# A change to a kernel

A Trainium2 kernel in raw Bass. Each change is traced through the code before it is run; then its result is given, and at the end why.

## The inputs

From the reference program:

~~~python
D_MODEL = 1024
BATCH = 1
SEQ = 512
DEPTH = 2
N_MIXERS = 2
D_FF = 2816
NORM_EPS = 1e-6
CHUNK = 64
HG_DK = 128
HG_HEADS = D_MODEL // HG_DK
HG_DV = D_MODEL // HG_HEADS
HG_IN = 4 * D_MODEL
N_HG_LAYERS = (DEPTH + 1) // 2
GD_QK_HEADS = 8
GD_V_HEADS = 16
GD_DK = 128
GD_DV = 128
GD_KEY = GD_QK_HEADS * GD_DK
GD_VAL = GD_V_HEADS * GD_DV
GD_QKV = 2 * GD_KEY + GD_VAL
GD_CONV = 4
GD_IN = GD_QKV + GD_VAL + 2 * GD_V_HEADS
N_GD_LAYERS = DEPTH // 2
kernel_name = "hgrn2_gdn_macaron_sandwich_trunk"
_drawn_inputs = setup_inputs
def setup_inputs(seed: int = 0) -> dict:
    key = jax.random.key(seed)
    ks = jax.random.split(key, 16)
    def nrm(k, shape, scale):
        return jax.random.normal(k, shape, jnp.float32) * scale
    dt = jnp.exp(jax.random.uniform(ks[13], (N_GD_LAYERS, GD_V_HEADS), jnp.float32,
                                    minval=math.log(1e-3), maxval=math.log(1e-1)))
    return {
        "x": nrm(ks[0], (BATCH, SEQ, D_MODEL), 1.0),
        "norm_gains": 1.0 + nrm(ks[1], (DEPTH, 6, D_MODEL), 0.02),
        "ffn1_w_in": nrm(ks[2], (DEPTH, D_MODEL, 2 * D_FF), D_MODEL ** -0.5),
        "ffn1_w_out": nrm(ks[3], (DEPTH, D_FF, D_MODEL), D_FF ** -0.5),
        "ffn2_w_in": nrm(ks[4], (DEPTH, D_MODEL, 2 * D_FF), D_MODEL ** -0.5),
        "ffn2_w_out": nrm(ks[5], (DEPTH, D_FF, D_MODEL), D_FF ** -0.5),
        "hg_w_in": nrm(ks[6], (N_HG_LAYERS, D_MODEL, HG_IN), D_MODEL ** -0.5),
        "hg_lower_bounds": 1.0 + nrm(ks[7], (N_HG_LAYERS, HG_HEADS * HG_DK), 0.1),
        "hg_norm_gain": 1.0 + nrm(ks[8], (N_HG_LAYERS, HG_DV), 0.02),
        "hg_w_out": nrm(ks[9], (N_HG_LAYERS, HG_HEADS * HG_DV, D_MODEL), D_MODEL ** -0.5),
        "gd_w_in": nrm(ks[10], (N_GD_LAYERS, D_MODEL, GD_IN), D_MODEL ** -0.5),
        "gd_conv_w": nrm(ks[11], (N_GD_LAYERS, GD_CONV, GD_QKV), GD_CONV ** -0.5),
        "gd_a_log": jnp.log(jax.random.uniform(ks[12], (N_GD_LAYERS, GD_V_HEADS), jnp.float32,
                                                minval=1.0, maxval=16.0)),
        "gd_dt_bias": dt + jnp.log(-jnp.expm1(-dt)),
        "gd_norm_gain": 1.0 + nrm(ks[14], (N_GD_LAYERS, GD_DV), 0.02),
        "gd_w_out": nrm(ks[15], (N_GD_LAYERS, GD_VAL, D_MODEL), GD_VAL ** -0.5),
    }
def setup_inputs(seed=0):
    import zlib
    import numpy as np
    out = dict(_drawn_inputs(seed))
    spreads = {}
    factors = {}
    for name, (base, spread) in spreads.items():
        noise = np.random.default_rng([zlib.crc32(name.encode()), seed]).standard_normal(out[name].shape)
        drawn = base * np.exp(spread * noise) if base else spread * noise
        out[name] = __import__('jax').numpy.asarray(drawn.astype(out[name].dtype))
    for name, factor in factors.items():
        out[name] = (out[name] * factor).astype(out[name].dtype)
    return out
~~~

## The kernel

This version passes the check below. Parts that the changes do not touch are left out, as marked.

~~~python
import concourse.bass as bass
from concourse import mybir
from contextlib import ExitStack
P = 128
TOK = 512
D = 1024
KD = D // P
FF = 2816
KF = FF // P
# ... lines 10 to 15 stand in the diff
GROUPS = 8
VH = 16
TAPS = 4
# ... lines 19 to 21 left out
TILES = 2 * NT
# ... lines 23 to 26 left out
CUTS = {"ffn": [0, 6, 12, 17, 22], "hg": [0, 8], "gd": [0, 8, 16]}
def trunk(nc, A, out, kinds=("ffn", "hg", "ffn", "ffn", "gd", "ffn")):
# ... lines 29 to 33 left out
    IN_UNITS = {"ffn": 2 * KF, "hg": 4 * HEADS, "gd": 1 + 6 * GROUPS}
# ... lines 35 to 42 left out
    with ctx:
        def sb(name, shape, dt=f32):
            return ctx.enter_context(nc.sbuf_tensor(name, shape, dt))
        def sem(name):
            return ctx.enter_context(nc.semaphore(name))
        x = sb("resid", [P, KD, TOK])
        h_hi = sb("h_hi", [P, KD, TOK], f32r)
        with nc.sbuf_tensor("m", [P, KD, TOK], f32) as m:
            pass
        h_lo = sb("h_lo", [P, KD, TOK], f32r)
        raw = sb("raw", [P, RING, UNIT])
        w_hi = sb("w_hi", [P, RING, UNIT], f32r)
        w_lo = sb("w_lo", [P, RING, UNIT], f32r)
# ... lines 56 to 65 stand in the diff
        ident = sb("ident", [P, P])
        upper = sb("upper", [P, P])
        with ExitStack() as region:
            def part(name, shape, dt=f32):
                return region.enter_context(nc.sbuf_tensor(name, shape, dt))
            act_hi = part("act_hi", [P, KF, TOK], f32r)
            act_lo = part("act_lo", [P, KF, TOK], f32r)
        with ExitStack() as region:
            def part(name, shape, dt=f32):
                return region.enter_context(nc.sbuf_tensor(name, shape, dt))
            o_hi = part("o_hi", [P, HEADS, TOK], f32r)
# ... lines 77 to 85 stand in the diff
            state = part("state", [P, NCH - 1, P])
            scan_keep = part("scan_keep", [P, TOK])
            causal = part("causal", [P, P])
            bound = part("bound", [P, HEADS])
            bound_rest = part("bound_rest", [P, HEADS])
            bound_tmp = part("bound_tmp", [P, 3, HEADS])
            hg_gain = part("hg_gain", [P, 1])
        with ExitStack() as region:
            def part(name, shape, dt=f32):
                return region.enter_context(nc.sbuf_tensor(name, shape, dt))
            with nc.sbuf_tensor("go_lo", [P, VH, TOK], f32r) as go_lo:
                pass
            gd_o = part("gd_o", [P, VH, TOK])
            with ExitStack() as inner:
                go_hi = inner.enter_context(nc.sbuf_tensor("go_hi", [P, EARLY, TOK], f32r))
            at = part("at", [P, TILES, P])
# ... lines 102 to 121 left out
            block_mask = part("block_mask", [P, 4])
            half_mask = part("half_mask", [P, 2])
# ... lines 124 to 129 stand in the diff
        ab_in, ab_exp = flat(attn)[0:AB, 0:TOK], flat(attn)[0:AB, TOK:2 * TOK]
        keep_rows, g_step = flat(at)[0:AB, 0:TOK], flat(at)[0:AB, TOK:2 * TOK]
# ... lines 132 to 142 left out
        bank = [ctx.enter_context(nc.psum_tensor(f"bank{i}", [P, TOK], f32)) for i in range(2)]
        four_banks = ctx.enter_context(nc.psum_tensor("bank", [P, 4 * TOK], f32))
# ... lines 145 to 148 left out
        lo_split = sem("lo_split")
# ... lines 150 to 152 left out
        const_made = sem("const_made")
# ... lines 154 to 232 left out
        vn_ready = sem("vn_ready")
        s_made = sem("s_made")
# ... lines 235 to 240 stand in the diff
        og_normed = sem("og_normed")
        og_ready = sem("og_ready")
# ... lines 243 to 265 left out
        q_scaled = sem("q_scaled")
# ... lines 267 to 270 left out
        g_scaled = sem("g_scaled")
        g_silu = sem("g_silu")
        scores_made = sem("scores_made")
        probs_ready = sem("probs_ready")
        ds_made = sem("ds_made")
# ... lines 276 to 281 stand in the diff
        o_normed = sem("o_normed")
        o_gated = sem("o_gated")
        o_hi_ready = sem("o_hi_ready")
        o_ready = sem("o_ready")
# ... lines 286 to 289 left out
        SKEW = KD - RING
# ... lines 291 to 346 left out
        def _(sp):
# ... lines 348 to 352 left out
            sp.wait_ge(lo_split, KD)
            def load(u, src, n=UNIT):
                if u[0] >= RING or not isinstance(u[1], int):
                    wait(sp, lo_split, count(u) - RING + 1 + SKEW)
                sp.dma_start(raw[:, u[0] % RING, 0:n], src).then_inc(raw_loaded[u[0] % RING], 16)
            def ffn(s):
                u0 = first_unit[s]
# ... lines 360 to 394 left out
            def deltanet(s):
                u0 = first_unit[s]
# ... lines 397 to 432 left out
        def _(act):
            def split(u):
# ... lines 435 to 437 left out
                nc.scalar.activation(w_hi[:, u[0] % RING, :], raw[:, u[0] % RING, :], ACT.Copy).then_inc(hi_split, 1)
# ... lines 439 to 446 left out
            def pre(s):
                for c in range(KD):
                    if s == 0:
                        cols = slice(c * P, (c + 1) * P)
                        act.wait_ge(first_loaded[c], 32)
                        nc.scalar.activation(w_hi[:, :, cols], raw[:, :, cols], ACT.Copy).then_inc(hi_split, 1)
                        act.wait_ge(const_loaded, N_CONST)
                        act.wait_ge(const_made, 3)
                    else:
                        act.wait_ge(x_ready, KD * (s - 1) + c + 1)
                    nc.scalar.activation(h_hi[:, c, :], x[:, c, :], ACT.Copy, scale=pre_gain(s, c)).then_inc(h_hi_ready, 1)
# ... lines 458 to 465 left out
            def ffn(s):
                u0 = first_unit[s]
                n0 = ffn_no[s] * KF
                def pair(u, n, par, first=False):
# ... lines 470 to 478 left out
                    nc.scalar.activation(act_hi[:, bass.ds(n, 1), :].rearrange("p a n -> p (a n)"), prod, ACT.Copy).then_inc(act_hi_ready, 1)
# ... lines 480 to 485 left out
            def out_tiles(s):
# ... lines 487 to 489 left out
                def four(i, last=False):
                    for t in range(max(tiles, 2)):
# ... lines 492 to 501 left out
                        nc.scalar.activation(m[:, bass.ds(c, 1), :].rearrange("p a n -> p (a n)"), bank[t % 2][:], ACT.Copy).then_inc(m_copied, 1)
# ... lines 503 to 511 left out
            def hgrn2(s):
                u0 = first_unit[s]
                act.wait_ge(hg_const, 4)
                nc.scalar.activation(bound_tmp[:, 2, :], bound_tmp[:, 1, :], ACT.Exp).then_inc(hg_const, 1)
                def step(j, gemm, chain):
                    u = (u0, 4 * j) if not isinstance(j, int) else (u0 + 4 * j, 0)
                    if chain:
                        act.wait_ge(v_transposed, j)
                        nc.scalar.activation(v_tok[:].rearrange("p t v -> p (t v)"), bank[2][:], ACT.Copy).then_inc(v_copied, 1)
# ... lines 521 to 537 left out
                        nc.scalar.activation(e_end[:], b_end[:], ACT.Exp).then_inc(end_ready, 1)
                        split(ahead(u, 5))
# ... lines 540 to 545 stand in the diff
                        act.wait_ge(o_summed, j)
                        wait(act, o_normed, j - 1)
                        nc.scalar.activation(o_rms[:], bank[3][:], ACT.Ln, bias=eps[:, 0:1], scale=1.0 / P).then_inc(o_logged, 1)
                        act.wait_ge(o_logged, j)
                        nc.scalar.activation(o_rms[:], o_rms[:], ACT.Exp, scale=-0.5).then_inc(o_root, 1)
                        act.wait_ge(o_gated, j)
                        nc.scalar.activation(o_hi[:, bass.ds(j - 1, 1), :].rearrange("p a n -> p (a n)"), o_fm[:], ACT.Copy).then_inc(o_hi_ready, 1)
                    if gemm:
                        act.wait_ge(q_scaled, j + 1)
                        nc.scalar.activation(q_act[:], q_in[:], ACT.Silu).then_inc(q_silu, 1)
                        split(ahead(u, 7))
                        act.wait_ge(g_scaled, j + 1)
                        nc.scalar.activation(g_act[:], g_in[:], ACT.Silu).then_inc(g_silu, 1)
# ... lines 559 to 564 left out
            def deltanet(s):
                u0 = first_unit[s]
                def copy(dst, src, scale=1.0):
                    return nc.scalar.activation(dst, src, ACT.Copy, scale=scale)
# ... lines 569 to 617 left out
                def keys_by_token(n):
                    act.wait_ge(k_trans, n + 1)
                    wait(act, s_made, 6 * n)
                    copy(kt[:], bank[4][:]).then_inc(kt_ready, 1)
                def values_by_token(n, e):
                    act.wait_ge(v_trans, 2 * n + e + 1)
                    wait(act, r_made, 6 * n)
                    copy(vt[:, e, :, :], bank[5 + e][:].rearrange("p (t v) -> p t v", v=P)).then_inc(vt_ready, 1)
                def gammas(n):
                    for e in range(2):
                        act.wait_ge(d_made, 2 * n + e + 1)
                        gamma = attn[:, e * NT:(e + 1) * NT, :]
                        nc.scalar.activation(gamma, gamma, ACT.Exp).then_inc(gam_ready, 1)
# ... lines 631 to 633 left out
                def evict_p5(n):
                    act.wait_ge(p5_made, n + 1)
                    copy(prod5[32:64, :, :], by_tile(3, SUB)[32:64, 0:TILES, :], -1.0)
                    copy(prod5[96:128, :, :], by_tile(3, SUB)[96:128, 0:TILES, :], -1.0).then_inc(p5_ready, 1)
                def evict_t5(n):
                    act.wait_ge(t5_made, n + 1)
                    copy(half_6[32:64, :, 0:32], by_tile(4, SUB)[32:64, 0:TILES, :]).then_inc(t5_ready, 1)
                def evict_u5(n):
                    act.wait_ge(u5_made, n + 1)
                    copy(inv_t[0:32, :, 32:64], by_tile(5, SUB)[0:32, 0:TILES, :])
                    copy(inv_t[64:96, :, 96:128], by_tile(5, SUB)[64:96, 0:TILES, :]).then_inc(u5_ready, 1)
                def evict_p6(n):
                    act.wait_ge(p6_made, n + 1)
                    copy(half_6[64:128, :, :], by_tile(6 if n else 2, CH)[64:128, :, :], -1.0).then_inc(p6_ready, 1)
                def evict_u6(n):
                    act.wait_ge(u6_made, n + 1)
                    copy(inv_t[0:CH, :, CH:P], by_tile(3, CH)[0:CH, :, :]).then_inc(u6_ready, 1)
                def new_value(g, t):
                    for e in range(2):
# ... lines 653 to 655 left out
                        copy(v_new[:, e, :], bank[5 + e][:, 0:P]).then_inc(vn_ready, 1)
                def out_square(g):
                    for e in range(2):
# ... lines 659 to 664 stand in the diff
                        nc.scalar.activation(y[:, e, :], bank[5 + e][:], ACT.Ln, bias=eps[:, 0:1], scale=1.0 / P).then_inc(on_logged, 1)
                    for e in range(2):
                        act.wait_ge(on_logged, 2 * g + e + 1)
                        nc.scalar.activation(y[:, e, :], y[:, e, :], ACT.Exp, scale=-0.5).then_inc(on_root, 1)
                def step(j):
# ... lines 670 to 690 left out
                    new_value(g, 3)
                    query_silu(j)
# ... lines 693 to 700 stand in the diff
                    row_gammas(j)
                    part_of(n0 + 5)
# ... lines 703 to 724 left out
                def head_high(i):
                    k = head_order[i]
                    act.wait_ge(og_ready, 2 * (k % KD) + k // KD + 1)
                    if i >= EARLY:
                        act.wait_ge(unit_used, u0 + z_unit(GROUPS - 1, 1) + 1)
                    copy(Highs()[:, k, :], gd_o[:, k, :]).then_inc(go_split, 1)
# ... lines 731 to 763 left out
                nc.scalar.activation(ab_exp, ab_exp, ACT.Ln, bias=ones[0:AB, 0:1]).then_inc(ab_act, 1)
# ... lines 765 to 813 left out
        def _(dve):
# ... lines 815 to 841 left out
            def ffn(s):
                u0 = first_unit[s]
                n0 = ffn_no[s] * KF
                def pair(u, n, b, first=False):
# ... lines 846 to 858 left out
                    nc.vector.tensor_tensor(act_lo[:, bass.ds(n, 1), :].rearrange("p a n -> p (a n)"), prod,
                                            act_hi[:, bass.ds(n, 1), :].rearrange("p a n -> p (a n)").bitcast(f32), ALU.subtract).then_inc(act_ready, 1)
# ... lines 861 to 877 left out
            def hgrn2(s):
                TT = nc.vector.tensor_tensor
                u0 = first_unit[s]
                dve.wait_ge(hg_loaded, N_HG)
                TT(bound_tmp[:, 1, :], bound_tmp[:, 0, :], bound_tmp[:, 0, :], ALU.subtract).then_inc(hg_const, 1)
# ... lines 883 to 889 left out
                TT(bound_tmp[:, 0, :], bound_tmp[:, 1, :], bound_tmp[:, 2, :], ALU.mult).then_inc(hg_const, 1)
                dve.wait_ge(hg_const, 7)
                TT(bound[:], bound_tmp[:, 0, :], bound_tmp[:, 0, :], ALU.subtract).then_inc(hg_const, 1)
# ... lines 893 to 902 left out
                def step(j, gemm, chain):
                    u = (u0, 4 * j) if not isinstance(j, int) else (u0 + 4 * j, 0)
                    tb = (0, 1, 0, 1) if chain else (0, 1, 2, 3)
                    TT = nc.vector.tensor_tensor
# ... lines 907 to 910 left out
                    if gemm:
# ... lines 912 to 916 left out
                        TT(f_in[:], bank[tb[0]][:], r, ALU.mult).then_inc(f_scaled, 1)
# ... lines 918 to 930 left out
                    if gemm:
# ... lines 932 to 942 left out
                        TT(by_chunk(b_mid), by_chunk(b), by_chunk(b)[:, :, CH // 2:CH // 2 + 1].to_broadcast([P, NCH, CH]), ALU.subtract).then_inc(b_centered, 1)
                        wait(dve, end_ready, j)
                        TT(by_chunk(b_end), by_chunk(b)[:, :, CH - 1:CH].to_broadcast([P, NCH, CH]), by_chunk(b), ALU.subtract).then_inc(b_ended, 1)
                        dve.wait_ge(unit_used, count(u) + 2)
                        wait(dve, v_transposed, j)
                        TT(v_fm[:], bank[tb[1]][:], r, ALU.mult).then_inc(i_scaled, 1)
# ... lines 949 to 954 stand in the diff
                        wait(dve, o_gated, j - 1)
                        nc.vector.scalar_tensor_tensor(out=osq[:], in0=bank[2][:], scalar=hg_gain[:], in1=o_rms[:], op0=ALU.mult, op1=ALU.mult).then_inc(o_normed, 1)
                        dve.wait_ge(o_normed, j)
                        wait(dve, o_ready, j - 1)
                        dve.wait_ge(g_silu, j)
                        TT(o_fm[:], osq[:], g_act[:], ALU.mult).then_inc(o_gated, 1)
                    if gemm:
                        dve.wait_ge(unit_used, count(u) + 3)
                        wait(dve, q_silu, j)
                        TT(q_in[:], bank[tb[2]][:], r, ALU.mult).then_inc(q_scaled, 1)
                    if chain:
                        dve.wait_ge(o_hi_ready, j)
                        TT(o_lo[:, bass.ds(j - 1, 1), :].rearrange("p a n -> p (a n)"), o_fm[:],
                           o_hi[:, bass.ds(j - 1, 1), :].rearrange("p a n -> p (a n)").bitcast(f32), ALU.subtract).then_inc(o_ready, 1)
                    if gemm:
                        dve.wait_ge(q_silu, j + 1)
                        TT(q_cen[:], q_act[:], e_pos[:], ALU.mult).then_inc(q_cen_ready, 1)
# ... lines 972 to 974 left out
                        TT(g_in[:], bank[tb[3]][:], r, ALU.mult).then_inc(g_scaled, 1)
# ... lines 976 to 981 left out
            def deltanet(s):
                TT = nc.vector.tensor_tensor
# ... lines 984 to 986 left out
                u0 = first_unit[s]
# ... lines 988 to 991 left out
                def drain(n, c):
                    dve.wait_ge(unit_used, u0 + n + 1)
                    wait(dve, conv_mac, 4 * c)
                    TT(pre[:, TAPS - 1:TAPS - 1 + TOK], bank[unit_bank(n)][:], r, ALU.mult).then_inc(drained, 1)
# ... lines 996 to 1018 left out
                def gate_out(g, e):
                    n = z_unit(g, e)
                    dve.wait_ge(unit_used, u0 + n + 1)
                    wait(dve, og_ready, 2 * (g - 1) + e + 1)
                    TT(z_a[:, e, :], bank[unit_bank(n)][:], r, ALU.mult).then_inc(drained, 1)
                def key_norm(i):
                    dve.wait_ge(k_root, i + 1)
                    TT(gd_o[:, i, :], gd_o[:, i, :], k_root_tile[:, i, :] if i < 4 else late_root(i), ALU.mult).then_inc(kn_ready, 1)
# ... lines 1027 to 1044 left out
                def substitute(cols):
                    for c in cols:
# ... lines 1047 to 1055 left out
                        TT(below, below, part, ALU.add).then_inc(lane_sub, 1)
# ... lines 1057 to 1073 left out
                def decayed_keys(n):
                    if n:
                        dve.wait_ge(kk_made, n)
                    for e in range(2):
                        dve.wait_ge(gam_ready, 2 * n + e + 1)
                        TT(at[:, tiles(e), :], attn[:, tiles(e), :], by_tile(3 if n else 2, P), ALU.mult).then_inc(at_ready, 1)
# ... lines 1080 to 1082 left out
                def probs_out(n):
                    dve.wait_ge(qk_made, n + 1)
                    for e in range(2):
                        TT(attn[:, tiles(e), :], attn[:, tiles(e), :], by_tile(7, P), ALU.mult).then_inc(pt_ready, 1)
# ... lines 1087 to 1098 left out
                def memory(g, t):
                    for e in range(2):
# ... lines 1101 to 1103 left out
                            TS(mem[:, e, 1, :], bank[3 + e][:, 0:P], 1.0, None, ALU.mult).then_inc(mem_ready, 1)
                        else:
# ... lines 1106 to 1111 stand in the diff
                        STT(out=y[:, e, :], in0=bank[(7, 2)[e]][:], scalar=gd_gain[:], in1=y[:, e, :],
                            op0=ALU.mult, op1=ALU.mult).then_inc(og_normed, 1)
                def out_gate(g, e):
                    dve.wait_ge(og_normed, 2 * g + e + 1)
                    dve.wait_ge(z_silu, 2 * g + e + 1)
                    TT(gd_o[:, place(g, e), :], y[:, e, :], z_a[:, e, :], ALU.mult).then_inc(og_ready, 1)
                def step(j):
# ... lines 1119 to 1161 left out
                    query(j, (1,))
                    lo(n0 + 4)
# ... lines 1164 to 1169 stand in the diff
                    decayed_keys(j)
                    if g == 0:
# ... lines 1172 to 1187 left out
                def head_low(i):
                    k = head_order[i]
                    dve.wait_ge(go_split, i + 1)
                    TT(Lows()[:, k, :], gd_o[:, k, :], Highs()[:, k, :].bitcast(f32), ALU.subtract).then_inc(go_ready, 1)
                def last_step(j):
# ... lines 1193 to 1211 left out
                    residual(g, 3)
                    lo(n0 + 4)
# ... lines 1214 to 1219 stand in the diff
                    out_gate(g, 0)
                    out_gate(g, 1)
# ... lines 1222 to 1229 left out
                dve.wait_ge(unit_used, u0 + 1)
                TT(ab_in, bank[0][0:AB, :], rms[0:AB, 0, :], ALU.mult).then_inc(drained, 1)
# ... lines 1232 to 1245 left out
                STT(out=g_row_tile[0:VH, :], in0=ab_in[0:VH, :], scalar=0.0, in1=ab_exp[0:VH, :], op0=ALU.min, op1=ALU.subtract).then_inc(ab_dve, 1)
# ... lines 1247 to 1254 left out
                TT(tab[:, 5, :, :], src[:, :, 0:VH], tab[:, 0, :, :], ALU.subtract).then_inc(ab_dve, 1)
# ... lines 1256 to 1261 left out
                TT(tab[:, 3, :, :], bank[3][:, 0:NT * VH].rearrange("p (t h) -> p t h", h=VH), tab[:, 0, :, :], ALU.subtract).then_inc(ab_dve, 1)
                dve.wait_ge(ab_dve, 11)
                TT(tab[:, 3, :, :], tab[:, 3, :, :], tab[:, 2, :, :], ALU.add).then_inc(ab_dve, 1)
# ... lines 1265 to 1292 left out
                dve.wait_ge(ab_act, 7)
                for j in range(1, GROUPS):
# ... lines 1295 to 1300 stand in the diff
            nc.vector.tensor_scalar(half_gains[:], gains[:], 0.5, None, ALU.mult).then_inc(const_made, 1)
            dve.wait_ge(const_made, 3)
            for c in range(KD):
                cols = slice(c * P, (c + 1) * P)
                dve.wait_ge(hi_split, c + 1)
                nc.vector.tensor_tensor(w_lo[:, :, cols], raw[:, :, cols], w_hi[:, :, cols].bitcast(f32), ALU.subtract).then_inc(lo_split, 1)
                low(0, c)
            for s, kind in enumerate(kinds):
                {"ffn": ffn, "hg": hgrn2, "gd": deltanet}[kind](s)
                boundary(s + 1)
        @block.gpsimd
        def _(pool):
            def total(q, c, par, first=False):
                pool.wait_ge(sq_done, KD * q + c + 1)
                if first:
# ... lines 1316 to 1337 left out
            def hgrn2(s):
                def head(j):
# ... lines 1340 to 1342 left out
                    nc.gpsimd.tensor_tensor(k_end[:], key[:], e_end[:], ALU.mult).then_inc(k_end_ready, 1)
                    pool.wait_ge(q_silu, j + 1)
                    wait(pool, o_made, j)
                    nc.gpsimd.tensor_tensor(q_int[:], q_act[:], e_all[:], ALU.mult).then_inc(q_int_ready, 1)
# ... lines 1347 to 1349 left out
            def deltanet(s):
# ... lines 1351 to 1365 left out
                TTp(lane_w[:], lane_g[:, 0, :, :], lane_g[:, 1, :, :], ALU.subtract).then_inc(lane_w_ready, 1)
                pool.wait_ge(lane_w_ready, 1)
                for x in range(2):
                    TTp(lane_n[x], lane_g[:, 0, x, :].unsqueeze(2).to_broadcast([P, SUB, SUB]),
                        lane_w[:, x, :].unsqueeze(1).to_broadcast([P, SUB, SUB]), ALU.subtract).then_inc(lane_diff, 1)
# ... lines 1371 to 1436 left out
        def _(pe):
            PASSES = ((0, 0), (0, 1), (1, 0))
            def sum_partitions(q):
# ... lines 1440 to 1443 left out
                nc.tensor.matmul(bank[4][:], ones[:], sq[:, POOLED % 2, :], start=False, stop=True).then_inc(sum_ready, 1)
            def blocks(dst, u, cols, moving, ks, first, last):
                r = u[0] % RING
                for n, k in enumerate(ks):
                    for wl, ml in PASSES:
                        w = (w_hi, w_lo)[wl][:, r, (cols + n) * P:(cols + n + 1) * P]
                        ins = nc.tensor.matmul(dst, w, moving[ml][:, k, :],
                                               start=first and n == 0 and (wl, ml) == (0, 0),
                                               stop=last and n == len(ks) - 1 and wl == 1)
                return ins
            def head_start(s):
                u0 = first_unit[s]
                if s:
                    pe.wait_ge(lo_split, u0 + RING + SKEW)
                for k in range(KD):
                    if s == 0:
                        pe.wait_ge(lo_split, k + 1)
# ... lines 1461 to 1467 left out
            def ffn(s):
                u0 = first_unit[s]
                n0 = ffn_no[s] * KF
                head_start(s)
                def four(i, banks):
                    for q in range(RING):
                        u = (u0 + q, 4 * i) if not isinstance(i, int) else (u0 + 4 * i + q, 0)
                        pe.wait_ge(lo_split, count(u) + 1 + SKEW)
                        if banks[q] < 5:
                            pe.wait_ge((gate_scaled, up_scaled)[q % 2], n0 + 2 * i + q // 2 - 1)
                        blocks(bank[banks[q]][:], u, 0, (h_hi, h_lo), range(KD), True, True).then_inc(unit_used, 1)
                four(1, (5, 6, 2, 3))
                with pe.Fori(2, 2 * KF // RING) as i:
                    four(i, (0, 1, 2, 3))
                def ready(k):
# ... lines 1483 to 1489 stand in the diff
                v0 = first_unit[s] + IN_UNITS[kinds[s]]
                def four(i, peeled=False):
                    for t in range(max(tiles, 2)):
                        if peeled and t == 0 and first_tile:
                            first_tile()
                            continue
                        c = tiles * i + t
                        if not peeled or t >= 2:
                            pe.wait_ge(m_copied, KD * s + c - 1)
                        for q in range(n_u):
# ... lines 1500 to 1506 stand in the diff
                            else:
                                ins = blocks(bank[t % 2][:], u, 0, moving, range(cuts[q], cuts[q + 1]), q == 0, q == n_u - 1)
                            ins.then_inc(unit_used, 1)
                step = max(tiles, 2) // tiles
                four(0, True)
                with pe.Fori(step, KD // tiles, step) as i:
                    four(i)
                sum_partitions(2 * s + 1)
            def hgrn2(s):
                u0 = first_unit[s]
                MM = nc.tensor.matmul
                head_start(s)
                def step(j, gemm, chain):
# ... lines 1520 to 1529 stand in the diff
                            pe.wait_ge(lo_split, count(u) + 1 + SKEW)
                            pe.wait_ge(free[t], j + (t >= 2))
                        ins = blocks(bank[t % 2][:], u, 2 * p, (h_hi, h_lo), [2 * p, 2 * p + 1], p == 0, p == 3)
# ... lines 1533 to 1539 stand in the diff
                        pe.wait_ge(ident_made, 4)
                        pe.wait_ge(i_scaled, j)
                        pe.wait_ge(q_scaled, j)
# ... lines 1543 to 1546 left out
                    piece()
                    if chain:
# ... lines 1549 to 1551 left out
                        for t in range(NT):
                            ins = MM(bank[5][:, t * P:(t + 1) * P], k_cen[:, t * P:(t + 1) * P],
# ... lines 1554 to 1560 stand in the diff
                        ins.then_inc(k_transposed, 1)
                    piece()
                    piece()
                    if chain:
# ... lines 1565 to 1567 left out
                        for n in range(NCH - 1):
                            r0 = n % 2 * CH
                            ins = MM(bank[6 + n % 2][:, n // 2 * P:(n // 2 + 1) * P], k_tok[r0:r0 + CH, n // 2, :],
                                     v_tok[r0:r0 + CH, n // 2, :], start=True, stop=True)
                        ins.then_inc(ds_made, 1)
                    for _ in range(4):
                        piece()
                    if chain:
# ... lines 1576 to 1578 left out
                        for t in range(NT):
                            MM(bank[2][:, t * P:(t + 1) * P], v_tok[:, t, :], probs[:, t, :], start=True, stop=False)
                            for n in (2 * t, 2 * t + 1):
                                if n:
# ... lines 1583 to 1593 stand in the diff
                step(1, True, True)
                with pe.Fori(2, HEADS) as j:
                    step(j, True, True)
# ... lines 1597 to 1603 stand in the diff
                u0 = first_unit[s]
                free_at = {4: 1, 5: 2, 6: 5, 7: 6, 9: 7, 10: 8}
                def chunk(b, t):
                    return bank[b][:, t * P:(t + 1) * P]
                def unit(n, parts):
                    if parts[0] == 0:
                        pe.wait_ge(lo_split, u0 + n + 1 + SKEW)
# ... lines 1611 to 1614 left out
                    for p in parts:
                        for x in range(4 * p, 4 * p + 4):
                            k, (wl, ml) = x // 3, PASSES[x % 3]
                            ins = MM(bank[unit_bank(n)][:], (w_hi, w_lo)[wl][:, (u0 + n) % RING, k * P:(k + 1) * P], (h_hi, h_lo)[ml][:, k, :],
# ... lines 1619 to 1621 left out
                def key_sum(i):
# ... lines 1623 to 1627 left out
                    MM(bank[4 + i][:], ones[:], y[:, i % 2, :], start=True, stop=True).then_inc(k_summed, 1)
# ... lines 1629 to 1640 left out
                def late_key_sum(i):
# ... lines 1642 to 1646 left out
                    MM(bank[5 + i % 2][:], ones[:], late_root(i), start=True, stop=True).then_inc(k_summed, 1)
# ... lines 1648 to 1685 left out
                def query_sum(n):
# ... lines 1687 to 1690 left out
                    MM(bank[2 if n else 3][:], ones[:], qn, start=True, stop=True).then_inc(q_summed, 1)
# ... lines 1692 to 1733 left out
                def new_values(g, t):
# ... lines 1735 to 1737 left out
                    for e in range(2):
# ... lines 1739 to 1741 left out
                        MM(bank[5 + e][:, 0:P], inv_t[:, e * NT + t, :], rhs, start=True, stop=True).then_inc(wr_made, 1)
                def state_add(g, t):
                    if g == 1 and t == 0:
                        pe.wait_ge(kkd_copied, 4)
                    for e in range(2):
                        pe.wait_ge(vd_ready, 6 * g + 2 * t + e + 1)
                        MM(bank[3 + e][:, 0:P], kt[:, t * P:(t + 1) * P], v_dec[:, e, :], start=True, stop=True).then_inc(s_made, 1)
                def state_read(g, t):
                    for e in range(2):
                        pe.wait_ge(mem_ready, 6 * g + 2 * (t - 1) + e + 1)
                        MM(bank[3 + e][:, 0:P], key_at(g, t), mem[:, e, t % 2, :], start=True, stop=True).then_inc(ks_made, 1)
                    pe.wait_ge(qg_ready, 2 * (g + 1))
                    for e in range(2):
                        MM(chunk((7, 2)[e], t), mem[:, e, t % 2, :], q_g[:, e, t * P:(t + 1) * P], start=True, stop=False)
                def attend(g, t):
                    for e in range(2):
                        pe.wait_ge(vn_ready, 8 * g + 2 * t + e + 1)
                        pe.wait_ge(pt_masked, 2 * g + 2)
                        ins = MM(chunk((7, 2)[e], t), v_new[:, e, :], attn[:, e * NT + t, :], start=t == 0, stop=True)
                        if t == NT - 1:
# ... lines 1762 to 1769 stand in the diff
                    first = 10 if j == 1 else q_unit(j)
                    todo = [(n, p) for n in range(first, q_unit(j + 1) if level else z_unit(g, 1) + 1) for p in range(6)]
                    def piece(m=1):
                        for n, p in todo[:m]:
                            unit(n, [p])
                        del todo[:m]
                    new_values(g, 0)
                    piece(each)
                    state_add(g, 0)
                    piece(each)
                    attend(g, 0)
                    for t in (1, 2):
                        state_read(g, t)
                        piece(each)
                        new_values(g, t)
                        piece(each)
                        state_add(g, t)
                        piece(each)
                        attend(g, t)
                    state_read(g, 3)
                    piece(each)
                    new_values(g, 3)
                    if level:
                        key_gram(j)
# ... lines 1794 to 1803 stand in the diff
                            late_key_sum(5)
                        piece()
                        level_p5(j)
                        piece(2)
# ... lines 1808 to 1812 left out
                        piece()
                        value_transpose(j, 0)
                        piece(2)
                        level_u5(j)
                        piece(2)
# ... lines 1818 to 1842 left out
                MM(bank[3][:, 0:NT * VH], ident[:, P - 1:P].to_broadcast([P, P]), tab[:, 0, :, :].rearrange("p t h -> p (t h)"), start=True, stop=True).then_inc(last_made, 1)
# ... lines 1844 to 1868 left out
                def first_tile():
                    v0 = u0 + IN_UNITS["gd"]
                    pe.wait_ge(drained, IN_UNITS["gd"])
                    pe.wait_ge(lo_split, v0 + 2 + SKEW)
# ... lines 1873 to 1883 left out
def kernel(**inputs):
# ... lines 1885 to 1892 left out
    hg = pack_cols(np, a["hg_w_in"][0]).reshape(4, HEADS, P, UNIT)[[1, 2, 0, 3]].transpose(1, 0, 2, 3)
# ... lines 1894 to 1932 left out
~~~

## The check

Each version is built for the chip and then run in the instruction-level simulator with its race detector on. The run must end, and the outputs must be finite and agree with the reference within bounds. A version can fail by a data race, a semaphore race, a deadlock, NaN or inf, wrong values, a read of memory that it has not written, or a refusal by the build. The simulator fills memory that was never written with NaN and refuses most reads of bytes that still belong to an earlier tile.

## Change 1, to the kernel above

~~~diff
--- before.py
+++ after.py
@@ -10,6 +10,7 @@
 UNIT = KD * P
 RING = 4
 HEADS = 8
+EARLY_HEADS = 7
 CH = 64
 NCH = TOK // CH
 NT = TOK // P
@@ -56,10 +57,13 @@
         gains = sb("gain_table", [P, 12 * KD])
         half_gains = sb("half_gains", [P, 12 * KD])
         ones = sb("ones", [P, P])
+        ones_r = sb("ones_r", [P, P], f32r)
         eps = sb("eps", [P, LINE])
         sq = sb("sq", [P, 2, TOK])
         acc = sb("acc", [P, TOK])
         rms = sb("rms", [P, 2, TOK])
+        with nc.sbuf_tensor("y_low", [P, 2, TOK], f32r) as y_low:
+            pass
         y = sb("y", [P, 2, TOK])
         gate = sb("gate", [P, TOK])
         up = sb("up", [P, TOK])
@@ -77,9 +81,13 @@
             o_lo = part("o_lo", [P, HEADS, TOK], f32r)
             f_in, g_in = gate, up
             (sig, forget, key, logf, b, b_mid, b_end, e_pos, e_neg, e_all, e_end, v_fm, q_in, q_act, g_act,
-             q_cen, k_cen, q_int, k_end, osq, o_rms, o_fm) = [part(n, [P, TOK]) for n in (
+             q_cen, k_cen, q_int, k_end, o_rms, o_fm) = [part(n, [P, TOK]) for n in (
                 "sig", "forget", "key", "logf", "b", "b_mid", "b_end", "e_pos", "e_neg", "e_all", "e_end", "v_fm",
-                "q_in", "q_act", "g_act", "q_cen", "k_cen", "q_int", "k_end", "osq", "o_rms", "o_fm")]
+                "q_in", "q_act", "g_act", "q_cen", "k_cen", "q_int", "k_end", "o_rms", "o_fm")]
+            with nc.sbuf_tensor("osq_low", [P, TOK], f32r) as osq_low:
+                pass
+            osq = part("osq", [P, TOK])
+            osq_high = part("osq_high", [P, TOK], f32r)
             v_tok = part("v_tok", [P, NT, P])
             k_tok = part("k_tok", [P, NT, P])
             probs = part("probs", [P, NT, P])
@@ -124,6 +132,7 @@
             gd_gain = part("gd_gain", [P, 1])
             gd_ab = part("gd_ab", [AB, 2])
             ea = part("ea", [AB, 1])
+            y_high = part("y_high", [P, 2, TOK], f32r)
         qn, lane_tmp, q_a = sq[:, 0, :], sq[:, 1, :], rms[:, 1, :]
         def flat(t):
             return t[:].rearrange("p a b -> p (a b)")
@@ -235,6 +244,8 @@
         mem_ready = sem("mem_ready")
         og_made = sem("og_made")
         og_squared = sem("og_squared")
+        og_high = sem("og_high")
+        og_low = sem("og_low")
         on_summed = sem("on_summed")
         on_logged = sem("on_logged")
         on_root = sem("on_root")
@@ -276,6 +287,8 @@
         state_ready = sem("state_ready")
         o_made = sem("o_made")
         o_squared = sem("o_squared")
+        o_high = sem("o_high")
+        o_low = sem("o_low")
         o_summed = sem("o_summed")
         o_logged = sem("o_logged")
         o_root = sem("o_root")
@@ -540,6 +553,8 @@
                     if chain:
                         act.wait_ge(o_made, j)
                         nc.scalar.activation(osq[:], bank[2][:], ACT.Square).then_inc(o_squared, 1)
+                        act.wait_ge(o_squared, j)
+                        nc.scalar.activation(osq_high[:], osq[:], ACT.Copy).then_inc(o_high, 1)
                     if gemm:
                         split(ahead(u, 6))
                     if chain:
@@ -659,6 +674,9 @@
                         act.wait_ge(og_made, 2 * g + e + 1)
                         wait(act, og_ready, 2 * (g - 1) + e + 1)
                         nc.scalar.activation(y[:, e, :], bank[(7, 2)[e]][:], ACT.Square).then_inc(og_squared, 1)
+                    for e in range(2):
+                        act.wait_ge(og_squared, 2 * g + e + 1)
+                        copy(y_high[:, e, :], y[:, e, :]).then_inc(og_high, 1)
                 def out_root(g):
                     for e in range(2):
                         act.wait_ge(on_summed, 2 * g + e + 1)
@@ -693,8 +711,8 @@
                     out_square(g)
                     query_square(j)
                     act.preload_act_table_set("natural_log_exp_and_others")
+                    gammas(j)
                     out_root(g)
-                    gammas(j)
                     if g == 0:
                         key_root(4)
                         key_root(5)
@@ -949,6 +967,10 @@
                         split(ahead(u, 5))
                         dve.wait_ge(neg_ready, j + 1)
                         TT(k_cen[:], key[:], e_neg[:], ALU.mult).then_inc(k_cen_ready, 1)
+                    if chain:
+                        dve.wait_ge(o_high, j)
+                        TT(osq_low[:], osq[:], osq_high[:].bitcast(f32), ALU.subtract).then_inc(o_low, 1)
+                    if gemm:
                         split(ahead(u, 6))
                     if chain:
                         dve.wait_ge(o_root, j)
@@ -1106,6 +1128,10 @@
                             dve.wait_ge(mem_ready, 6 * g + 2 * t + e - 1)
                             STT(out=mem[:, e, (t + 1) % 2, :], in0=mem[:, e, t % 2, :], scalar=tab[:, 4, t, h:h + 1],
                                 in1=bank[3 + e][:, 0:P], op0=ALU.mult, op1=ALU.add).then_inc(mem_ready, 1)
+                def out_low(g):
+                    for e in range(2):
+                        dve.wait_ge(og_high, 2 * g + e + 1)
+                        TT(y_low[:, e, :], y[:, e, :], y_high[:, e, :].bitcast(f32), ALU.subtract).then_inc(og_low, 1)
                 def out_norm(g):
                     for e in range(2):
                         dve.wait_ge(on_root, 2 * g + e + 1)
@@ -1164,6 +1190,7 @@
                     query(j, (2, 3))
                     log_gamma(j, 0)
                     log_gamma(j, 1)
+                    out_low(g)
                     value_drain(j, 0)
                     value(j, 0, (0, 1, 2))
                     out_norm(g)
@@ -1214,6 +1241,7 @@
                     for i in range(5, 9):
                         head_low(i)
                     gate_out(g, 1)
+                    out_low(g)
                     for i in range(9, EARLY):
                         head_low(i)
                     out_norm(g)
@@ -1295,6 +1323,7 @@
                     step(j)
                 last_step(GROUPS)
                 out_splits(s)
+            nc.vector.memset(ones_r[:].bitcast(f32), 1.0)
             nc.vector.memset(ones[:], 1.0).then_inc(const_made, 1)
             nc.vector.memset(eps[:], 1e-6).then_inc(const_made, 1)
             dve.wait_ge(const_loaded, N_CONST)
@@ -1483,7 +1512,7 @@
                     if k in (0, KF - 2, KF - 1):
                         pe.wait_ge(act_ready, n0 + max(k + 1, KF - 2))
                 out_proj(s, (act_hi, act_lo), ready)
-            def out_proj(s, moving, ready, first_tile=None):
+            def out_proj(s, moving, ready, first_tile=None, begun=0):
                 cuts = CUTS[kinds[s]]
                 n_u = len(cuts) - 1
                 tiles = RING // n_u
@@ -1500,7 +1529,10 @@
                             k = t * n_u + q
                             u = (v0 + k, 4 * i) if not isinstance(i, int) else (v0 + k + 4 * i, 0)
                             pe.wait_ge(lo_split, count(u) + 1 + SKEW)
-                            if peeled and t == 0:
+                            if peeled and t < begun:
+                                ready(EARLY_HEADS)
+                                ins = blocks(bank[t][:], u, EARLY_HEADS, moving, [EARLY_HEADS], False, True)
+                            elif peeled and t == 0:
                                 for k in range(cuts[q], cuts[q + 1]):
                                     ready(k)
                                     ins = blocks(bank[t % 2][:], u, k - cuts[q], moving, [k], k == 0, k == cuts[-1] - 1)
@@ -1520,10 +1552,26 @@
                     first = isinstance(j, int)
                     free = (f_scaled if first else q_scaled, i_scaled if first else g_scaled, f_scaled, i_scaled)
                     at = [0]
+                    def out_block():
+                        c, k = at[0] // EARLY_HEADS, at[0] % EARLY_HEADS
+                        at[0] += 1
+                        if c == 2:
+                            return
+                        if at[0] == 1:
+                            pe.wait_ge(o_ready, EARLY_HEADS)
+                            pe.wait_ge(q_scaled, HEADS)
+                        if k == 0:
+                            pe.wait_ge(lo_split, u0 + IN_UNITS["hg"] + c + 1 + SKEW)
+                        if c == 1 and k == 0:
+                            pe.wait_ge(g_scaled, HEADS)
+                        blocks(bank[c][:], (u0 + IN_UNITS["hg"] + c, 0), k, (o_hi, o_lo), [k], k == 0, False)
                     def piece():
+                        if not gemm:
+                            out_block()
+                            return
                         t, p = at[0] // 4, at[0] % 4
                         at[0] += 1
-                        if not gemm or t == 4:
+                        if t == 4:
                             return
                         u = (u0 + t, 4 * j)
                         if p == 0:
@@ -1533,7 +1581,7 @@
                         if p == 3:
                             ins.then_inc(unit_used, 1)
                     piece()
-                    if first:
+                    if first and gemm:
                         for _ in range(4):
                             piece()
                     if chain:
@@ -1554,7 +1602,8 @@
                                      q_cen[:, t * P:(t + 1) * P], start=True, stop=True)
                         ins.then_inc(scores_made, 1)
                         pe.wait_ge(k_end_ready, j)
-                        pe.wait_ge(g_scaled, j)
+                        if first and j == 1:
+                            pe.wait_ge(g_scaled, 1)
                         wait(pe, o_logged, j - 1)
                         for t in range(NT):
                             ins = nc.tensor.transpose(bank[3][:, t * P:(t + 1) * P], k_end[:, t * P:(t + 1) * P], ident[:])
@@ -1583,11 +1632,13 @@
                                     ins = MM(bank[2][:, n * CH:(n + 1) * CH], state[:, n - 1, :],
                                              q_int[:, n * CH:(n + 1) * CH], start=False, stop=n % 2 == 1)
                         ins.then_inc(o_made, 1)
-                    for _ in range(3):
+                    for _ in range(3 if gemm else 1):
                         piece()
                     if chain:
-                        pe.wait_ge(o_squared, j)
-                        MM(bank[3][:], ones[:], osq[:], start=True, stop=True).then_inc(o_summed, 1)
+                        pe.wait_ge(o_high, j)
+                        MM(bank[3][:], ones_r[:], osq_high[:], start=True, stop=False)
+                        pe.wait_ge(o_low, j)
+                        MM(bank[3][:], ones_r[:], osq_low[:], start=False, stop=True).then_inc(o_summed, 1)
                     piece()
                     for _ in range(4):
                         piece()
@@ -1597,7 +1648,7 @@
                 step(HEADS, False, True)
                 def ready(k):
                     pe.wait_ge(o_ready, k + 1)
-                out_proj(s, (o_hi, o_lo), ready)
+                out_proj(s, (o_hi, o_lo), ready, begun=2)
             def deltanet(s):
                 MM = nc.tensor.matmul
                 head_start(s)
@@ -1762,8 +1813,10 @@
                             ins.then_inc(og_made, 1)
                 def out_sums(g):
                     for e in range(2):
-                        pe.wait_ge(og_squared, 2 * g + e + 1)
-                        MM(bank[5 + e][:], ones[:], y[:, e, :], start=True, stop=True).then_inc(on_summed, 1)
+                        pe.wait_ge(og_high, 2 * g + e + 1)
+                        MM(bank[5 + e][:], ones_r[:], y_high[:, e, :], start=True, stop=False)
+                        pe.wait_ge(og_low, 2 * g + e + 1)
+                        MM(bank[5 + e][:], ones_r[:], y_low[:, e, :], start=False, stop=True).then_inc(on_summed, 1)
                 def step(j, each):
                     g = j - 1
                     level = j < GROUPS
@@ -1794,10 +1847,10 @@
                         key_transpose(j)
                     piece(each)
                     attend(g, 3)
-                    piece(2 * each)
+                    piece(5 if level else 2)
                     out_sums(g)
                     if level:
-                        piece(4)
+                        piece(1)
                         query_sum(j)
                         if j == 1:
                             late_key_sum(4)
~~~

### Trace

1. Hunks in order.
   - EARLY_HEADS = 7.
   - SBUF: `ones_r`; `y_low` opened and closed just before `y`; `osq_low` the same before `osq`; `osq_high`; `y_high`.
   - Semaphores og_high, og_low, o_high, o_low.
   - ACT: a Copy to `osq_high`, two copies to `y_high`, and `gammas(j)` ahead of `out_root(g)`.
   - DVE: `osq_low`, `out_low` in two places, and a memset of `ones_r`.
   - PE: `out_proj(begun)`, `out_block` on banks 0 and 1, a narrower g_scaled wait, `range(3 if gemm else 1)`, split sums in bank 3 and banks 5/6, and new piece counts in deltanet.

2. Space. Common part in bytes: six 16 KiB tensors 98304; gains 768; `ones` and `ones_r` 1024; sq 4096, acc 2048, rms 4096, y 4096, gate 2048, up 2048; ident and upper 1024. That is 119552 plus eps.
   - hg region: o_hi and o_lo 32768; 21 + osq + osq_high = 23 tensors, 47104; v_tok, k_tok, probs 6144; state 3584; scan_keep 2048; causal 512; small ones 164. That is 92324, total 211876 plus eps against about 212992 (208 KiB). LINE is not printed; about 230 floats fit.
   - ffn region: 119552 + 90112 = 209664 plus eps.
   - The gd region gains 4096, but its lines 102 to 121 are left out, so its total cannot be formed.

3. Aliases. `y_low` is released before `y = sb("y", ...)`, the form `m` and `h_lo` use, so the two share bytes; likewise `osq_low` and `osq`. `TT(osq_low[:], osq[:], osq_high...)` is an in-place subtract of equal shape at 4 bytes per element, each element read before its own write. Are the squares needed afterwards? The next use of `osq` is the STT that overwrites it, and `y` is overwritten by Ln. Nothing reads the lost squares.

4. `ones_r` is written as f32 through `bitcast(f32)` and read as f32r. 1.0 is exact. The Trainium skill does not say that a float32r matmul refuses an operand written as fp32. The memset has no increment, but the next DVE instruction increments const_made, and PE's first read follows long chains of DVE waits.

5. hgrn2 square, head j. ACT: o_made j, Square, wait o_squared j, Copy, o_high j. DVE: o_high j, subtract, o_low j. PE: o_high j, first MM `start=True, stop=False`, o_low j, second MM stop, o_summed.
   - Overwrites: ACT passed `o_gated, j` of the previous head before the next Square, and o_summed of that head before the next Copy. The STT writes osq after o_root j, hence after both matmuls. Each rewrite is covered.

6. Could that chain lock? For j=2, PE issues 1+1+2+4 = 8 pieces before o_made, i.e. units 8 and 9, then three pieces of unit 10, then waits on o_low. DVE, before o_low, needs `split(ahead(u, 5))` = unit 13, which frees with unit 9: already issued. The split of unit 14 needs unit 10, whose fourth piece follows the sum. On DVE `split(ahead(u, 6))` now stands after osq_low, and on ACT the Copy stands before split 6. For j=1, 12 pieces precede o_made, units 4 to 6; the next needs i_scaled 2, which DVE issues ahead of osq_low. No cycle.

7. Removed `pe.wait_ge(g_scaled, j)`: bank 3 is read as `tb[3]` only for head 0 (tb is 0,1,0,1 when chained). `if first and j == 1` keeps that wait. For j ≥ 2 the last reader of bank 3 is Ln, held by `wait(pe, o_logged, j - 1)`. Bank 2's STT reader of head j-1 comes before q_scaled j on DVE, and PE waits q_scaled j.

8. `out_block`, step(8). Pieces: 1+1+2+4+1+1+4 = 14 = 2*7, so c=0,1 with k=0..6; c=2 is never reached.
   - First trip: o_ready 7 (heads 0 to 6, from DVE step 7), q_scaled 8 (bank 0's last reader), lo_split u0+32+1+4.
   - Trip 8: c=1, lo_split one higher, g_scaled 8 (bank 1's last reader). All come from DVE step 7, which needs only PE step 7.
   - Chain banks are 2, 3, 5, 6, 7 on the printed lines, disjoint from 0 and 1.

9. Finish in `out_proj`. tiles = 4, u = (v0+t, 0), the units `out_block` used. For t=0,1: `ready(7)` waits o_ready 8, weight columns 7, `start` False, `stop` True, then unit_used. Only k=0's first pass has start. Tiles 2 and 3 wait m_copied. The ffn and gd calls keep begun=0. Sums are complete.

10. deltanet sums. `copy(y_high...)` waits og_squared; the earlier y_high readers ended with on_summed, which ACT passed in the previous out_root. PE waits og_high and og_low; Ln rewrites y after on_summed. Banks 5 and 6 were read by the v_new copies, and attend waits vn_ready.

11. Order in a main step. DVE: query (2,3), log_gamma 0 and 1, out_low, value_drain. ACT: out_square, query_square, gammas, out_root. gammas needs d_made; its producer is not printed, and the name and place point to log_gamma, before out_low. out_low needs og_high, before gammas on ACT. No loop appears there. In last_step, out_low follows head_low(5..8) and gate_out(g,1); ACT's head_high order is left out.

12. Piece counts. With each=1: ten pieces, then 2+4 before, 5+1 now; equal at six. PE opens the third unit before out_sums; `lo(n0 + 4)` stands ahead of out_low, so weights are split, and its bank wait is on left-out lines. The last step: 10+2 = 12, two whole units, so gate_out's unit_used is met.
   - If some step uses each=2 (j=1 starts at 10), old 4+4 = 8 becomes 6. Would two pieces be left undone, withholding a unit_used? That depends on the call and on lines 1808 to 1812 and 1818 to 1842, which are left out. Printed lines do not show a shortage.

13. Weighing. Every printed hazard closes. The riskiest new access is the early accumulation in banks 0 and 1, closed by `pe.wait_ge(q_scaled, HEADS)` and `pe.wait_ge(g_scaled, HEADS)`. What remains is a possible deadlock from fewer pieces in the first deltanet step, then a build refusal over space or f32r. The forecast is a pass with moderate confidence.

Verdict before the run: it passes the check (chance of passing: 66 in 100).

### Result

The version passed the check. It also gave the right result on a Trainium2 chip.

## Why change 1 passed

A near version read memory that it had not written, or went out of bounds:

~~~text
RuntimeError: Attempt to read data for sbuf tensor ones (id: 16) accessed memory that's potentially conflicting with
  - ones_r (line 59, 
~~~

From that version to this one:

~~~diff
--- before.py
+++ after.py
@@ -57,7 +57,6 @@
         gains = sb("gain_table", [P, 12 * KD])
         half_gains = sb("half_gains", [P, 12 * KD])
-        with nc.sbuf_tensor("ones_r", [P, P], f32r) as ones_r:
-            pass
         ones = sb("ones", [P, P])
+        ones_r = sb("ones_r", [P, P], f32r)
         eps = sb("eps", [P, LINE])
         sq = sb("sq", [P, 2, TOK])
@@ -1325,5 +1324,6 @@
                 last_step(GROUPS)
                 out_splits(s)
-            nc.vector.memset(ones_r[:].bitcast(f32), 1.0).then_inc(const_made, 1)
+            nc.vector.memset(ones_r[:].bitcast(f32), 1.0)
+            nc.vector.memset(ones[:], 1.0).then_inc(const_made, 1)
             nc.vector.memset(eps[:], 1e-6).then_inc(const_made, 1)
             dve.wait_ge(const_loaded, N_CONST)
~~~

The easiest place to break was the new constant. PE still reads `ones` as float32, in the left-out-of-change key and query sums such as `MM(bank[4 + i][:], ones[:], y[:, i % 2, :], ...)`, and now also reads `ones_r` as f32r. In the passing version each has its own bytes, `ones_r = sb("ones_r", [P, P], f32r)`, and its own write: `nc.vector.memset(ones_r[:].bitcast(f32), 1.0)` and `nc.vector.memset(ones[:], 1.0).then_inc(const_made, 1)`. const_made still reaches 3 through `ones`, `eps` and `half_gains`.

The near version opened and closed `ones_r` just before `ones`, so the two shared bytes, and filled them only under `ones_r`. Its message refuses a read of `ones` as conflicting with `ones_r`. The deciding rule comes from the message: for most reads, bytes last written under one tensor's name may not be read under another's, though the value there was 1.0. What that aliasing does on a chip is not run.

The remaining overlays obey the rule. `osq` is written by Square, read, overwritten as `osq_low`, read by PE, then rewritten by the STT before its next read. `y` and `y_low` alternate the same way, with Ln as the rewrite.

The trace in hindsight. The forecast was right. Step 3 decided most of it: for both overlays it named the rewrite, the STT for `osq` and Ln for `y`, that comes before the next read under the old name. Step 4 found the memset of `ones_r`, but did not say that `ones` keeps a separate allocation and memset, which is the point the near version broke. Step 11's order of `d_made` rested on a name and place guess, and step 12's each=2 case on a call that is left out. The result settles for the check the doubts about space, the f32r operand written through a bitcast, and a deadlock from fewer pieces; the correct chip run agrees.

To carry over. When a change adds a second tensor for the same constant or lays one tensor over another, check that for every read under each name the last write to those bytes was under that same name; equal values under the other name do not satisfy this simulator.
